# A change to a kernel

A Trainium2 kernel in Tile. Each change is traced through the code before it is run; then its result is given, and at the end why.

## The inputs

From the reference program:

~~~python
D_MODEL = 1024
BATCH = 1
SEQ = 512
DEPTH = 1
D_MIX = D_MODEL
D_GROUP = D_MIX // 4
HEAD_DIM = 64
N_HEADS = D_GROUP // HEAD_DIM
Q_BLOCK = 128
RWKV_LORA = 32
CONV_WIDTH = 4
LRU_C = 8.0
RMS_EPS = 1e-6
GN_EPS = 64e-5
N_RWKV_SHIFT = 3 * D_GROUP + 2 * RWKV_LORA
N_IN = 14 * D_GROUP + N_HEADS + 2 * RWKV_LORA
DEPTH_2 = 2
GRID_W = 64
CTX_LEN = 256
N_MIXERS = 4
GROUP_W = D_MODEL // N_MIXERS
MIX_W = N_MIXERS * GROUP_W
N_FOURIER = GROUP_W // HEAD_DIM
N_DIFF = GROUP_W // HEAD_DIM
DIFF_QK = HEAD_DIM // 2
DIFF_V = HEAD_DIM
N_NA = GROUP_W // HEAD_DIM
NA_KH_MAX = 8
NA_KW = 16
N_GMLP = GROUP_W // HEAD_DIM
CHUNK = 128
D_FF = 2816
CONV_W = 3
ROPE_BASE = 10000.0
EPS = 1e-6
IN_W = GROUP_W + 3 * GROUP_W + 3 * GROUP_W + 2 * GROUP_W
_drawn_inputs = setup_inputs
def setup_inputs(seed=0):
    out = dict(first_inputs(seed))
    for name, value in second_inputs(seed + 1).items():
        if name != "x":
            out[name + "_2"] = value
    return out
def setup_inputs(seed=0):
    import zlib
    import numpy as np
    out = dict(_drawn_inputs(seed))
    spreads = {}
    factors = {'rwkv_w2': 8.0,
     'rwkv_a0': 4.527,
     'rwkv_a2': 4.866,
     'rwkv_k_k': 4.205,
     'rwkv_k_a': 3.335,
     'rwkv_ln_g': 4.309,
     'rwkv_ln_b': 8.0,
     'lru_b_a': 8.0,
     'lru_b_x': 8.0,
     'g_mix_2': 8.0,
     'g_ffn_2': 6.663,
     'diff_qn_2': 8.0,
     'diff_kn_2': 8.0,
     'diff_lam_2': 8.0,
     'diff_subln_2': 64.0,
     'na_qn_2': 8.0,
     'na_kn_2': 8.0,
     'na_rpb_2': 64.0,
     'gmlp_norm_2': 8.0,
     'gmlp_b_2': 8.0,
     'ffn_conv_b_2': 7.089}
    for name, (base, spread) in spreads.items():
        noise = np.random.default_rng([zlib.crc32(name.encode()), seed]).standard_normal(out[name].shape)
        drawn = base * np.exp(spread * noise) if base else spread * noise
        out[name] = jnp.asarray(drawn.astype(out[name].dtype))
    for name, factor in factors.items():
        out[name] = (out[name] * factor).astype(out[name].dtype)
    return out
~~~

## The kernel

This version passes the check below. Parts that the changes do not touch are left out, as marked.

~~~python
import math
from contextlib import ExitStack, contextmanager
import numpy as np
import concourse.bass as bass
import concourse.tile as tile
from concourse import mybir
F32 = mybir.dt.float32
F32R = mybir.dt.float32r
BF16 = mybir.dt.bfloat16
AF = mybir.ActivationFunctionType
ALU = mybir.AluOpType
AX = mybir.AxisListType
P = 128
D = 1024
KT = 8
N = 512
NC_ = 256
G = 256
H = 4
DFF = 2816
NFF = 22
FF_CHUNKS = ((0, 6), (6, 6), (12, 5), (17, 5))
NEG = -1e30
KW0 = math.exp(-0.5)
RMS_EPS = 1e-6
GN_EPS = 64e-5
WIN0 = (0, 8, 24, 32)
OUT2 = (((2, 6, 7, 0, 1), (4, 5, 3)),) * 2
OUT_LATE = False
CON_STEPS = {4: "l", 7: "a", 9: "n"}
OUT1 = ((2, 3, 6, 7), (4, 5, 0, 1))
W_BUFS = dict(wr=3, wh=2, wl=2)
N_BUFS = 5
NORM_POOL = (6,)
FINAL_POOL = (1, 4, 6)
# ... lines 36 to 42 stand in the diff
SEQ_N = SEQ_E = SEQ_G = True
POOL_SPLIT = (("e1", "gm"), ())
M_BANKS = dict(dz=4, da="dz", nz=1, nf="nz", dt=1, nt="dt", ft="dt")
C1 = dict(norm_g=8, mu=7, w0=2, a0=2, k_k=2, k_a=2, r_k=2, ln_g=2, ln_b=2,
          conv0=2, conv1=2, conv2=2, conv3=2, conv_b=2, b_a=2, b_x=2, lam=2,
          final_g=8, b_forget=1)
C2 = dict(b_ada=48, g_mix=8, g_ffn=8, fc0=44, fc1=44, fc2=44, fcb=44, subln=1, nqn=1, nkn=1, gn=2)
R2 = dict(dqn=32, dkn=32, dlam=128)
def _offsets(spec):
    off, o = {}, 0
    for k, n in spec.items():
        off[k] = (o, n)
        o += n
    return off, o
C1_OFF, C1_N = _offsets(C1)
C2_OFF, C2_N = _offsets(C2)
R2_OFF, R2_N = _offsets(R2)
class Stream:
# ... lines 61 to 64 left out
class Kern:
    def __init__(self, ctx, tc, a, out, taps=None):
# ... lines 67 to 71 left out
        self.xp = pool("xp")
# ... lines 73 to 81 left out
    def nm(self, s="t"):
        self.uid += 1
        return f"{s}{self.uid}"
    @contextmanager
    def phase(self, name, banks, lanes):
        with self.tc.tile_pool(name="ps_" + name, bufs=1, space=bass.MemoryType.PSUM, reuse_waits="tile") as psp, \
                self.tc.tile_pool(name="wk_" + name, bufs=1, reuse_waits="tile") as work:
            self.psp, self.work, self.banks, self.lanes = psp, work, banks, lanes
            yield
    def ps(self, shape, tag):
        if tag == "ff":
            self.uid += 1
            tag = "mm" if self.uid % 4 == 0 else tag
        if isinstance(self.banks.get(tag), str):
            tag = self.banks[tag]
        if tag == "mm":
            return self.psm.tile(shape, F32, name=self.nm("ps"), tag="mm", bufs=2)
        return self.psp.tile(shape, F32, name=self.nm("ps"), tag=tag, bufs=self.banks[tag])
    def t2(self, n=512):
        if self.lane == "n":
            t = self.np.tile([P, 512], F32, name=self.nm("t2"), tag="t2", bufs=N_BUFS)
        else:
            t = self.work.tile([P, 512], F32, name=self.nm("t2"), tag="t2" + self.lane, bufs=self.lanes[self.lane])
        return t if n == 512 else t[:, :n]
    def small(self, shape, dt=F32, tag=None, bufs=8):
        return self.sm.tile(shape, dt, name=self.nm("sm"), tag=tag or "sm" + self.lane, bufs=bufs)
    def dma(self, out, in_):
        if out.dtype == F32R:
            out = out.bitcast(F32)
        if in_.dtype == F32R:
            in_ = in_.bitcast(F32)
        self.nc.sync.dma_start(out, in_)
# ... lines 114 to 116 left out
    def copy(self, out, in_):
        self.nc.any.tensor_copy(out, in_)
    def split(self, hi, lo, src, eng=None):
        self.nc.scalar.copy(hi, src)
        (eng or self.nc.vector).tensor_tensor(lo, src, hi.bitcast(F32), ALU.subtract)
    def weights(self, dram, nk):
        w, parts = nk * P, []
        for q in range(2):
            raw, hi, lo = (self.wtile(t, F32 if t == "wr" else F32R)[:, :w] for t in ("wr", "wh", "wl"))
            self.dma(raw, dram[:, q * w : (q + 1) * w])
            self.split(hi, lo, raw, self.weng)
            parts.append((hi, lo))
        return parts
    def wtile(self, tag, dt=F32):
        return self.wp.tile([P, 1024], dt, name=self.nm(tag), tag=tag, bufs=W_BUFS[tag])
    def proj_a(self, dram, rhs, evac, nk=KT, tag="mm", order=None):
        nc = self.nc
        parts = self.weights(dram, nk)
        for j in range(2):
            hi, lo = parts[j]
            acc = [self.ps([P, n], tag) for _, _, n in rhs]
            for q, k in enumerate(order or range(nk)):
                wh, wl = hi[:, k * P : (k + 1) * P], lo[:, k * P : (k + 1) * P]
                for s, (fh, fl, _) in enumerate(rhs):
                    nc.tensor.matmul(acc[s], wh, fh(k), start=(q == 0), stop=False)
                    nc.tensor.matmul(acc[s], wh, fl(k), start=False, stop=False)
                if not self.late:
                    for s, (fh, fl, _) in enumerate(rhs):
                        nc.tensor.matmul(acc[s], wl, fh(k), start=False, stop=(q == nk - 1))
            if self.late:
                for q, k in enumerate(order or range(nk)):
                    for s, (fh, fl, _) in enumerate(rhs):
                        nc.tensor.matmul(acc[s], lo[:, k * P : (k + 1) * P], fh(k), start=False, stop=(q == nk - 1))
            for s in range(len(rhs)):
                evac(j, s, acc[s])
    def proj_b(self, dram, groups, tag="mm", at=None, seq=False):
        nc = self.nc
        parts = self.weights(dram, KT)
        def step(bank, lhs, b, i, k, start, stop):
            fh, fl = lhs[2 * b + i]
            hi, lo = parts[k // 4]
            wh, wl = (t[:, (k % 4) * 256 : (k % 4 + 1) * 256] for t in (hi, lo))
# ... lines 159 to 161 left out
        if seq:
            for lhs, evac in groups:
                for b in range(len(lhs) // 2):
                    bank = self.ps([P, 2, 256], tag)
                    for i in range(2):
                        for k in range(KT):
                            step(bank, lhs, b, i, k, k == 0, k == KT - 1)
# ... lines 169 to 171 left out
        for lhs, evac, *t in groups:
            for b in range(len(lhs) // 2):
                banks.append((self.ps([P, 2, 256], t[0] if t else tag), lhs, b, evac))
        order = [(k,) for k in range(KT)] if at is not None else (range(4), range(4, KT))
        for ks in order:
            if at is not None and ks[0] in at:
                at[ks[0]]()
            for bank, lhs, b, evac in banks:
                for i in range(2):
                    for k in ks:
                        step(bank, lhs, b, i, k, k == 0 and i == 0, k == KT - 1 and i == 1)
                if at is None and ks[-1] == KT - 1:
                    evac(b, bank)
        if at is not None:
            for bank, lhs, b, evac in banks:
# ... lines 187 to 205 left out
    def consts(self):
        nc, cp, a = self.nc, self.cp, self.a
        self.c1 = self._ld(cp, "cols1", [P, C1_N])
        cc = cp.tile([P, KT, 2], F32, name="ccv")
        self.dma(cc, a["cc"])
# ... lines 211 to 220 left out
        sg = self.small([P, KT, 2], tag="sg", bufs=1)
        nc.scalar.activation(sg, cc, AF.Sigmoid)
        self.sc = cp.tile([P, KT, 32], F32, name="sc")
        nc.gpsimd.memset(self.sc, 0.0)
        nc.vector.tensor_tensor(self.sc[:, :, 0:2], cc, sg, ALU.mult)
        nc.scalar.activation(s1, s1, AF.Ln)
        nc.vector.tensor_scalar(s2, lam, -1.0, 0.0, ALU.mult, ALU.max)
        nc.vector.tensor_tensor(s2, s1, s2, ALU.subtract)
        nc.vector.tensor_scalar_mul(self.lam8, s2, 8.0)
    def consts2(self):
        nc, cp = self.nc, self.cp
        ld = lambda key, shape, src=None: self._ld(cp, key, shape, src)
        self.ident = ld("ident", [P, P])
        self.hsum = ld("hsum", [P, P])
        self.caus = cp.tile([P, 2, P], BF16, name="caus")
        self.identb = cp.tile([P, P], BF16, name="identb")
        nc.vector.tensor_copy(self.identb, self.ident)
        self.identr = cp.tile([P, P], F32R, name="identr")
        nc.vector.tensor_copy(self.identr, self.ident)
        self.cs64 = self._ld(cp, "cs64", [P, 256])
    def _ld(self, pool, key, shape, src=None, name=None):
        t = pool.tile(shape, F32, name=name or key)
        self.dma(t, self.a[key] if src is None else src)
# ... lines 244 to 247 left out
    def add_sq(self, s, k, key="ss", scale=1.0, first=None):
        sq = self.t2(s.n)
        self.nc.scalar.activation(sq, s.x[:, k, :], AF.Square, scale=scale)
        if (k == 0) if first is None else first:
# ... lines 252 to 263 left out
    def spread(self, s, r):
        tp = self.ps([P, s.n], self.ntag)
        for t in range(s.nt):
            self.nc.tensor.matmul(tp[:, t * P : (t + 1) * P], r[:, t : t + 1].to_broadcast([P, P]), self.ident,
                                  start=True, stop=True)
        out = self.t2(s.n)
        self.copy(out, tp)
# ... lines 271 to 278 left out
    def scale2(self, eng, out, x, col, r):
        if eng is self.nc.gpsimd:
# ... lines 281 to 284 left out
    def norm_split(self, s, gcol, hH, hL, mcol=None):
        nc = self.nc
        for k in range(KT):
            t = self.t2(s.n)
            self.scale2(nc.gpsimd if k in NORM_POOL else nc.vector, t, s.x[:, k, :], gcol(k), s.r)
            if mcol is None:
                self.split(hH[:, k, :], hL[:, k, :], t)
            else:
                nc.scalar.activation(hH[:, k, :], t, AF.Identity, bias=mcol(k))
                nc.vector.scalar_tensor_tensor(hL[:, k, :], t, mcol(k), hH[:, k, :].bitcast(F32),
                                               ALU.add, ALU.subtract)
    def xy(self, s):
        pool = self.xp if s.n == N else self.cxp
        return pool.tile([P, KT, s.n], F32, name=self.nm("xy"), tag="xy" + s.name, bufs=1)
    def load_x(self, s):
        s.x = self.xy(s)
        for k in range(0, KT, 2):
            self.dma(s.x[:, k : k + 2], s.xd[:, k : k + 2])
        for k in range(KT):
            self.add_sq(s, k)
    def store_x(self, s):
        s.xd = self.dp.tile([P, KT, s.n], F32, name=self.nm("xd"), tag="xd" + s.name, bufs=2)
        for k in range(0, KT, 2):
            self.dma(s.xd[:, k : k + 2], s.x[:, k : k + 2])
    def res(self, s, d):
        t = self.t2(s.n)
        self.dma(t, s.xd[:, d])
        return t
    def h_tiles(self, n, s="x"):
        pool = self.hp if n == N else self.cxp
        hH = pool.tile([P, KT, n], F32R, name=self.nm("hH"), tag="hH" + s, bufs=1)
        hL = pool.tile([P, KT, n], F32R, name=self.nm("hL"), tag="hL" + s, bufs=1)
        return hH, hL
    def transpose(self, out, in_):
        k = in_.partition_size() if hasattr(in_, "partition_size") else in_.shape[0]
        self.nc.tensor.transpose(out, in_, self.ident[:k, :k])
    def first_block(self, s, con, filler):
        nc, a = self.nc, self.a
        with self.phase("b1", dict(rw=3, at=2, ad=1), B_LANES):
# ... lines 324 to 327 left out
            self.dma(tmp, a["caus"])
# ... lines 329 to 335 left out
            steps = dict(rw=self.rwkv, ad=filler, fq=lambda: v.update(f=self.qkv(0, 1, 2, 0)), fo=lambda: self.fox(v["f"]),
                         sq=lambda: v.update(s=self.qkv(4, 5, 6, 2)), st=lambda: self.stick(v["s"]), lr=self.lru,
# ... lines 338 to 347 left out
        side = dict(l=lambda: self.load_x(con), a=lambda: self.rstd_a(con), n=con_norm)
# ... lines 349 to 361 left out
        for _ in self.out_split(s, a["wout1"], *OUT1, first, second, hook):
            pass
        self.tap("x1", s.x)
    def final_a(self, s):
# ... lines 366 to 368 left out
        for e, sums in enumerate((s.ss, s.sg)):
# ... lines 370 to 381 left out
    def final_norm(self, s):
        s.r1 = self.spread(s, s.r1)
        for k in range(KT):
# ... lines 385 to 388 left out
        for row, c in which:
# ... lines 390 to 395 left out
    def qkv(self, cq, ck, cv, row):
        nc, a = self.nc, self.a
        self.lane = "qkv"
        kt, v = ([self.t2() for _ in range(2)] for _ in range(2))
# ... lines 400 to 402 left out
        self.proj_a(a["win1"][ck], [self.hx], lambda j, s, acc: self.copy(kt[j], acc))
        self.proj_b(a["win1"][cv], [(self.lhs_x, lambda b, bank: self.copy(
# ... lines 405 to 407 left out
    def flip(self, p, nk, tag):
# ... lines 409 to 412 left out
        self.copy(pt[:, : nk * P], tp[:, : nk * P])
        return pt
    def pv_pair(self, pts, vals, g, out, grid=None, tag="at"):
        acc = self.ps([P, P], tag)
        for kt, v in enumerate(vals):
# ... lines 418 to 421 left out
        self.copy(out, acc if grid is None else grid(acc))
    def fox(self, qkv):
        nc = self.nc
        qp, kt, v = qkv
        self.lane = "at"
        for qt in range(4):
            nk = (qt + 1) * P
            pts = []
            for h in range(H):
                z = self.ps([P, 512], "at")
                nc.tensor.matmul(z[:, :nk], qp(h)[:, qt * P : (qt + 1) * P], kt(h)[:, :nk],
                                 start=True, stop=False)
                nc.tensor.matmul(z[:, :nk], self.sel[:, h : h + 1].to_broadcast([P, P]), self.cumr[:, :nk],
# ... lines 435 to 442 left out
                pts.append(self.flip(p, qt + 1, "at"))
# ... lines 444 to 446 left out
    def stick(self, qkv):
        nc = self.nc
        qp, kt, v = qkv
        self.lane = "at"
        for qt in range(4):
            nk = (qt + 1) * P
            pts = []
            for h in range(H):
                z = self.ps([P, 512], "at")
# ... lines 456 to 462 left out
                nc.vector.tensor_tensor_scan(keep[:, ::-1], keep[:, ::-1],
                                             self.zero.to_broadcast([P, nk]), 1.0, ALU.mult, ALU.add)
                nc.vector.tensor_tensor(beta[:, : nk - 1], beta[:, : nk - 1], keep[:, 1:nk], ALU.mult)
                pts.append(self.flip(beta, qt + 1, "at"))
# ... lines 467 to 469 left out
    def rwkv(self):
        nc, a = self.nc, self.a
        work = self.work
        self.lane = "rw"
        stmp = self.small([P, 4])
        self.dma(stmp, a["sel"])
        self.sel = self.small([P, 4], F32R, tag="sel", bufs=1)
        nc.vector.tensor_copy(self.sel, stmp)
        masks = work.tile([P, 704], BF16, name="masks")
        for i in (0, 352):
            t = self.t2(352)
            self.dma(t, a["masks"][:, i : i + 352])
            nc.vector.tensor_copy(masks[:, i : i + 352], t)
        gmask = masks[:, 0:256].rearrange("p (a t) -> p a t", a=2)
        lmask = masks[:, 256:704].rearrange("p (a t) -> p a t", a=7)
        lora = self.t2()
        self.dma(lora, a["lora"])
# ... lines 487 to 496 left out
        def ev_low(j, s, acc):
# ... lines 498 to 500 left out
            else:
# ... lines 502 to 511 left out
                self.cumr = self.work.tile([P, 512], F32R, name="cumr")
                nc.gpsimd.memset(self.cumr.bitcast(F32), 0.0)
                nc.scalar.activation(self.cumr[0:4, :], s1, AF.Copy, scale=-1.0)
                lo = self.t2()[0:4, :]
                nc.vector.scalar_tensor_tensor(self.cumr[32:36, :], s1, -1.0, self.cumr[0:4, :].bitcast(F32),
                                               ALU.mult, ALU.subtract)
# ... lines 518 to 523 left out
        pairs = [dict(hp=hp, r=fs["r", hp], k=fs["k", hp], v=fs["v", hp]) for hp in range(2)]
        for d in pairs:
            self.rwkv_operands(d, low["t"], lora)
        for d in pairs:
            self.rwkv_gram(d, gmask)
        self.rwkv_inverse(pairs, lmask)
        for d in pairs:
            self.rwkv_free(d)
        for b in range(4):
            for d in pairs:
                self.rwkv_block(d, b)
        for d in pairs:
            self.rwkv_finish(d)
    def rwkv_operands(self, d, low, lora):
# ... lines 538 to 540 left out
        t4 = lambda t: t.rearrange("p (b t) -> p b t", b=4)
# ... lines 542 to 545 left out
        ss = self.ps([P, N], "rw")
        nc.tensor.matmul(ss, self.hsum, sq, start=True, stop=True)
# ... lines 548 to 551 left out
        zw = self.ps([P, N], "rw")
# ... lines 553 to 555 left out
        za = self.ps([P, N], "rw")
# ... lines 557 to 560 left out
        on = self.ones
        for b in range(4):
            s = slice(b * P, (b + 1) * P)
            nc.vector.tensor_tensor_scan(cs[:, s], on, sg[:, s], 0.0, ALU.mult, ALU.add)
        mid = self.small([P, 4], tag="mid", bufs=2)
        fac = self.small([P, 4], tag="fac", bufs=2)
        nc.vector.tensor_copy(mid, t4(cs)[:, :, 63])
        nc.vector.tensor_tensor(fac, t4(cs)[:, :, 127], mid, ALU.subtract)
        nc.vector.tensor_tensor(fac[:, 0:3], fac[:, 0:3], mid[:, 1:4], ALU.add)
        nc.scalar.activation(fac, fac, AF.Exp, scale=-KW0)
        nc.vector.tensor_tensor(t4(cs), t4(cs), mid.rearrange("p (b o) -> p b o", o=1).to_broadcast([P, 4, P]),
                                ALU.subtract)
        nc.vector.tensor_tensor(sg, cs, sg, ALU.subtract)
# ... lines 574 to 586 left out
        bs = self.ps([P, N], "rw")
        nc.tensor.matmul(bs, self.hsum, bon, start=True, stop=True)
        nc.vector.tensor_tensor(bon, bs, v, ALU.mult)
        ar = self.work.tile([P, 4, 2, P], F32, name=self.nm("ar"), tag="ar", bufs=2)
        nc.gpsimd.tensor_tensor(ar[:, :, 0, :], t4(ea), t4(kk), ALU.mult)
        nc.gpsimd.tensor_tensor(ar[:, :, 1, :], t4(er), t4(r), ALU.mult)
        nc.vector.tensor_tensor(kk, kk, ra, ALU.mult)
        be = kk
        nc.vector.tensor_tensor(be, kk, eb, ALU.mult)
        ka = kt_
        nc.vector.tensor_tensor(ka, kt_, eb, ALU.mult)
        tok = {}
        for key, src in (("al", ar[:, :, 0]), ("be", t4(be)), ("ka", t4(ka)), ("v", t4(v))):
            tp = self.ps([P, N], "rw")
            for b in range(4):
                self.transpose(tp[:, b * P : (b + 1) * P], src[:, b])
            t = self.t2()
            self.copy(t, tp)
            tok[key] = t
        d.update(ar=ar, be=be, ka=ka, tok=tok, fac=fac, st=None,
                 tk=lambda key, h, b: tok[key][:, b * P + h * 64 : b * P + h * 64 + 64])
    def rwkv_gram(self, d, gmask):
# ... lines 609 to 621 stand in the diff
                    for i in range(2):
# ... lines 623 to 684 stand in the diff
        up, z, tk = d["up"], d["z"], d["tk"]
# ... lines 686 to 705 stand in the diff
            upz = self.ps([P, 2, 64], "rw")
            nc.tensor.matmul(upz, d["at"][:, b, :], st, start=True, stop=True)
# ... lines 708 to 731 stand in the diff
        y8 = yt.rearrange("p (g i) -> p g i", i=64)
        bc = lambda t: t.rearrange("p (g o) -> p g o", o=1).to_broadcast([P, 8, 64])
        mean = self.small([P, 8])
        nc.vector.reduce_sum(mean, y8, AX.X)
        nc.vector.tensor_scalar_mul(mean, mean, 1.0 / 64)
        nc.vector.tensor_tensor(y8, y8, bc(mean), ALU.subtract)
        sq = self.t2()
        nc.scalar.activation(sq, yt, AF.Square)
        var = self.small([P, 8])
        nc.vector.reduce_sum(var, sq.rearrange("p (g i) -> p g i", i=64), AX.X)
        rs = self.rstd_small(var, 1.0 / 64, GN_EPS)
        nc.vector.tensor_tensor(y8, y8, bc(rs), ALU.mult)
        tp = self.ps([P, N], "rw")
        for b in range(4):
            self.transpose(tp[:, b * P : (b + 1) * P], yt[:, b * P : (b + 1) * P])
        yo = self.t2()
        nc.scalar.activation(yo, tp, AF.Identity, bias=col("ln_b"), scale=col("ln_g"))
        y = self.y[:, 4 + hp, :]
        nc.vector.tensor_tensor(y, yo, y, ALU.add)
    def lru(self):
# ... lines 752 to 754 left out
        self.dma(lw, a["lruw"])
# ... lines 756 to 782 left out
            nc.vector.tensor_tensor_scan(self.y[:, 6 + j, :], av, ii, 0.0, ALU.mult, ALU.add)
        self.proj_a(a["win1"][13], [self.hx], ev)
    def col2(self, key, j=0):
        o, n = C2_OFF[key]
        return self.c2[:, o + j : o + j + 1]
    def row2(self, key):
        o, n = R2_OFF[key]
        return self.r2[:, o : o + n]
    def layer_consts(self, li):
        a, cp = self.a, self.lp
        self.c2 = cp.tile([P, C2_N], F32, name=self.nm("c2"), tag="c2", bufs=2)
        self.dma(self.c2, a["cols2"][li])
    def layer_rows(self, li):
        self.r2 = self.lp.tile([P, R2_N], F32, name=self.nm("r2"), tag="r2", bufs=1)
        self.dma(self.r2, self.a["rows2"][li])
    def ada(self, li):
        nc, a = self.nc, self.a
        self.lane = "n"
# ... lines 801 to 815 stand in the diff
            self.transpose(tp, row)
            o = C2_OFF["b_ada"][0] + 4 * g
            nc.vector.tensor_tensor(mod[:, 4 * g : 4 * g + 4, :], tp.rearrange("p (j c) -> p j c", c=32)[:, :, 0:2],
                                    self.c2[:, o : o + 4].rearrange("p (j o) -> p j o", o=1).to_broadcast([P, 4, 2]),
                                    ALU.add)
        return self.c2, mod, self.gain_mod(mod)
    def ada_rows(self, li):
        nc, a = self.nc, self.a
        mod = self.lp.tile([P, 48, 2], F32, name=self.nm("mod"), tag="mod", bufs=2)
        nc.gpsimd.memset(mod, 0.0)
        v = self.work.tile([P, 2, D], F32, name="cr")
        self.dma(v, a["ccr"])
        nc.scalar.activation(v, v, AF.Silu)
        for t in range(48):
            w = self.work.tile([P, D], F32, name=self.nm("wr"), tag="adw", bufs=2)
            self.dma(w, a["wadaT"][t])
            for i in range(2 if t < 16 else 1):
                out = self.work.tile([P, D], F32, name=self.nm("ado"), tag="ado", bufs=1)
                nc.vector.tensor_tensor_reduce(out, w, v[:, i], 1.0, 0.0, ALU.mult, ALU.add, mod[:, t, i : i + 1])
        o, n = C2_OFF["b_ada"]
        nc.vector.tensor_tensor(mod, mod, self.c2[:, o : o + n].rearrange("p (j o) -> p j o", o=1)
                                .to_broadcast([P, n, 2]), ALU.add)
        return self.c2, mod, self.gain_mod(mod)
    def gain_mod(self, mod):
        nc = self.nc
        g = self.lp.tile([P, 2, KT, 2], F32, name=self.nm("gmod"), tag="gmod", bufs=2)
        for q, (key, m) in enumerate((("g_mix", 1), ("g_ffn", 4))):
            o = C2_OFF[key][0]
            nc.vector.scalar_tensor_tensor(
                g[:, q], mod[:, m * 8 : m * 8 + 8, :], 1.0,
                self.c2[:, o : o + 8].rearrange("p (c o) -> p c o", o=1).to_broadcast([P, 8, 2]),
# ... lines 847 to 850 left out
    def modulated(self, s, q, m):
        s.hH, s.hL = self.h_tiles(s.n, s.name)
        g = self.gmod[:, q, :, s.idx]
        if s.r1 is not None:
            g = self.lp.tile([P, KT], F32, name=self.nm("gf"), tag="gf", bufs=1)
# ... lines 856 to 858 left out
    def second_block(self, lat, con):
        nc, tc, a = self.nc, self.tc, self.a
        for li in range(2):
# ... lines 862 to 865 left out
            with self.phase(f"m{li}", M_BANKS, M_LANES):
                self.mp = self.work
# ... lines 868 to 870 left out
                def side(*steps):
                    def run():
                        lane, self.lane, self.ntag = self.lane, "n", "nz"
                        for st in steps:
                            st()
# ... lines 876 to 891 left out
                at = ({K_A: side(na_)}, {K_B: side(nb_)})
                v = {}
                def d0():
                    v["d0"] = self.diff_first(li, d, [lat, con] if last else [con, lat], at, side(bufs))
# ... lines 896 to 907 left out
                def gm():
# ... lines 909 to 922 left out
            with self.phase(f"f{li}", dict(ff=6), {}):
                self.ffn(li, streams)
                self.tap(f"xo_{li}", lat.x)
                if last:
                    for k in range(0, KT, 2):
                        self.dma(self.out[:, k : k + 2], lat.x[:, k : k + 2])
# ... lines 929 to 933 left out
    def joint(self, tag, bufs, dt=F32, w=N + NC_, pool=None):
        return (pool or self.mp).tile([P, w], dt, name=self.nm(tag), tag=tag, bufs=bufs)
    def rhs(self, s):
        return (lambda k: s.hH[:, k, :], lambda k: s.hL[:, k, :], s.n)
    def lhs(self, s):
# ... lines 939 to 977 left out
    def out_split(self, s, dram, ra, rb, first, second, hook=lambda i: None):
# ... lines 979 to 981 left out
        def piece(o, ks):
            w = len(ks) * P
            raw, hi, lo = (self.wtile(t, F32 if t == "wr" else F32R)[:, :w] for t in ("wr", "wh", "wl"))
            self.dma(raw, dram[:, o : o + w])
            self.split(hi, lo, raw, self.weng)
            acc = self.ps([P, s.n], "mm")
            for q, k in enumerate(ks):
                wh, wl = hi[:, q * P : (q + 1) * P], lo[:, q * P : (q + 1) * P]
# ... lines 990 to 993 left out
        runs = [(d, ra, lambda d, acc: first(d, acc, False)) for d in ra] + [(d, rb, second) for d in ra] + \
            [(d, ra + rb, lambda d, acc: first(d, acc, True)) for d in rb]
        o = 0
        for i, (d, ks, ev) in enumerate(runs):
# ... lines 998 to 1005 left out
    def fourier(self, li, streams):
        nc, a = self.nc, self.a
        self.lane = "n"
        self.proj_a(a["win2a"][li, 0], [self.rhs(s) for s in streams],
                    lambda j, q, acc: self.copy(streams[q].y[:, j, :], acc))
        for s in streams:
            m = s.n // 2
            tabs = [self.wtile("wr")[:, : 4 * m] for _ in range(s.nt // 2)]
            for u, t in enumerate(tabs):
                self.dma(t, a["dft" + s.name][u])
            part = lambda tt, o, w: tabs[tt // 2][:, o + tt % 2 * w : o + (tt % 2 + 1) * w]
            for j in range(2):
                pf = [self.t2().rearrange("p (i d) -> p i d", i=2) for _ in range(s.nt // 2)]
                for t in range(s.nt // 2):
# ... lines 1020 to 1023 left out
                    self.copy(pf[t], pp)
                c = self.ps([P, m + 1], "mm")
                sn = self.ps([P, m - 1], "mm")
# ... lines 1027 to 1029 left out
                for tt in range(s.nt):
                    nc.tensor.matmul(sn, pf[tt // 2][:, tt % 2, P:256], part(tt, 2 * m + 2, m - 1),
                                     start=(tt == 0), stop=(tt == s.nt - 1))
                sb = self.t2(m)[:, 1:]
                nc.scalar.copy(sb, sn)
                y = s.y[:, j, :]
                nc.vector.tensor_tensor(y[:, 1:m], c[:, 1:m], sb, ALU.subtract)
                nc.vector.tensor_tensor(y[:, m + 1 : s.n][:, ::-1], c[:, 1:m], sb, ALU.add)
                nc.scalar.copy(y[:, 0 : m + 1 : m], c[:, 0 : m + 1 : m])
    def gmlp(self, li, streams):
        nc, a = self.nc, self.a
        self.lane = "n"
        self.proj_a(a["win2a"][li, 1], [self.rhs(s) for s in streams],
                    lambda j, q, acc: self.copy(streams[q].y[:, 6 + j, :], acc))
        ws = self.mp.tile([P, 512], F32, name=self.nm("gws"), tag="gws", bufs=1)
        self.dma(ws, a["gws"][li])
        bs = self.mp.tile([P, 256], F32, name=self.nm("gbs"), tag="gbs", bufs=1)
        self.dma(bs, a["gbs"][li])
        fs = []
        def evv(s):
            def ev(b, bank):
                f = self.t2()
                self.copy(f.rearrange("p (i d) -> p i d", i=2), bank)
                fs.append((s, b, f))
            return ev
        self.proj_b(a["win2b"][li, 6], [(self.lhs(s), evv(s), *TAG_G[s.idx]) for s in streams], seq=SEQ_G)
        for t in [f for _, _, f in fs[::-1]] + [s.y[:, 6:8, :] for s in streams]:
            nc.scalar.activation(t, t, AF.Gelu_apprx_tanh)
        for s, b, f in fs:
# ... lines 1059 to 1068 left out
            for j in range(2):
                nc.vector.scalar_tensor_tensor(t[:, j], acc[:, j], self.col2("gn", j),
                                               bs[:, j * P : (j + 1) * P].rearrange("p (o q) -> p o q", o=1)
                                               .to_broadcast([P, 2, P]), ALU.mult, ALU.add)
# ... lines 1073 to 1081 left out
    def head_scale(self, out, src, r, nh):
        w = src.shape[1] // nh
        self.nc.vector.tensor_tensor(out.rearrange("p (h d) -> p h d", h=nh), src.rearrange("p (h d) -> p h d", h=nh),
                                     r.rearrange("p (h o) -> p h o", o=1).to_broadcast([P, nh, w]), ALU.mult)
    def diff_setup(self, li, lat, con, ctx_out):
        nc = self.nc
        self.lane = "d"
        dp = self.work
# ... lines 1090 to 1097 left out
        nc.vector.tensor_tensor(lam, es[:, 0:1], es[:, 1:2], ALU.subtract)
# ... lines 1099 to 1103 left out
        sn = dp.tile([P, 4, 2, 32], F32, name=self.nm("rsn"), tag="rsn", bufs=1)
        bc = lambda x, w: x.rearrange("p (o d) -> p o d", o=1).to_broadcast([P, 4, w])
        for q in range(2):
            self.dma(cs[:, :, q], self.a["rope"][:, 0])
            self.dma(sn[:, :, q], self.a["rope"][:, 1])
            nc.vector.tensor_tensor(cs[:, :, q], cs[:, :, q], bc(gains[:, q], 32), ALU.mult)
            for e in range(2):
                half = sn[:, :, q, e * 16 : e * 16 + 16]
# ... lines 1112 to 1118 left out
        return dict(lat=lat, con=con, qs=qs, nlam=nlam, sub=sub, gains=gains, cs=cs, sn=sn, va=va)
    def diff_heads(self, d, s, b, bank, out=None):
        nc = self.nc
        cs, sn, gains = d["cs"], d["sn"], d["gains"]
# ... lines 1123 to 1126 left out
        o = self.t2() if out is None or s is d["lat"] else out
        h4 = lambda x: x.rearrange("p (a h d) -> p a h d", a=4, h=4)
        bc = lambda x, w: x.rearrange("p t a (o d) -> p (t a) o d", o=1).to_broadcast([P, 4, 4, w])
        if s is d["lat"]:
            tt = slice(2 * b, 2 * b + 2)
            nc.gpsimd.tensor_tensor(h4(o), h4(t), bc(cs[:, tt], 32), ALU.mult)
            t2 = self.t2()
            for e in range(2):
                nc.vector.tensor_tensor(h4(t2)[:, :, :, e * 16 : e * 16 + 16],
                                        h4(t)[:, :, :, (1 - e) * 16 : (1 - e) * 16 + 16],
                                        bc(sn[:, tt, :, e * 16 : e * 16 + 16], 16), ALU.mult)
            eih = lambda x, dims: x.rearrange("p (" + dims + " d) -> p e i d", e=2, i=2)
            dst = t if out is None else out
            nc.vector.tensor_tensor(eih(dst, "e i"), eih(o, "i e"), eih(t2, "i e"), ALU.add)
            return dst
        for i in range(2):
            hh = lambda x, dims: x.rearrange("p (" + dims + " h d) -> p i e h d", e=2, i=2, h=4)[:, i]
            nc.gpsimd.tensor_tensor(hh(o, "e i"), hh(t, "i e"), gains.rearrange("p a (o d) -> p a o d", o=1)
                                    .to_broadcast([P, 2, 4, 32]), ALU.mult)
        return o
    def diff_stack(self, d, s, b, o, ks, qst):
        nc = self.nc
        w = slice(s.off + b * 256, s.off + b * 256 + 256)
        for e, (dst, hs) in enumerate(((qst, slice(0, 2)), (ks, slice(0, 3, 2)))):
# ... lines 1151 to 1153 left out
            st = self.work.tile([P, 8, 3, 32], F32R, name=self.nm("hl"), tag="hl", bufs=2)
            nc.scalar.copy(st[:, :, hs], src.to_broadcast([P, 8, 2, 32]))
            nc.vector.tensor_tensor(st[:, :, 2 - e], src[:, :, 0], st[:, :, 0].bitcast(F32), ALU.subtract)
            for m in range(0, 4, 2):
                tp = self.ps([P, 2, 256], "dt")
                for j in range(2):
                    for i in range(2):
                        nc.tensor.matmul(tp[0:96, j, i * P : (i + 1) * P],
                                         st[:, 4 * i + m + j].rearrange("p a d -> p (a d)"), self.identr,
                                         start=True, stop=True)
                self.copy(dst[0:96, m : m + 2, w], tp[0:96])
    def diff_operands(self):
        ks, qst = (self.work.tile([P, 4, N + NC_], F32R, name=self.nm(t), tag=t, bufs=1) for t in ("ks", "qst"))
        self.nc.gpsimd.memset(ks[96:99].bitcast(F32), 1.0)
        return ks, qst
    def diff_first(self, li, d, order, at, bufs):
# ... lines 1170 to 1172 left out
        for q, s in enumerate(order):
            def evqk(b, bank, s=s):
                self.diff_stack(d, s, b, self.diff_heads(d, s, b, bank), ks, qst)
            def evv(b, bank, s=s):
                t = s.off // P + 2 * b
                self.copy(va[:, t : t + 2], bank)
            self.proj_b(a["win2b"][li, 0], [(self.lhs(s), evqk)], at={} if q else at[0])
            if q:
                bufs()
            self.proj_b(a["win2b"][li, 2], [(self.lhs(s), evv)], tag=TAG_V[q], at=None if q else at[1])
# ... lines 1183 to 1232 left out
        nm = sum(s.nt for s in qs)
# ... lines 1234 to 1455 left out
    runs = [(d, ra) for d in ra] + [(d, rb) for d in ra] + [(d, ra + rb) for d in rb]
# ... lines 1457 to 1460 left out
def _win1(w):
    z = lambda n: np.zeros((D, n), w.dtype)
    c = lambda o, n=G: w[:, o : o + n]
    rw = 2052
# ... lines 1465 to 1529 left out
    row = np.concatenate([np.asarray(src[k]).reshape(-1) for k in R2])
# ... lines 1531 to 1545 left out
def _arrays2(i):
# ... lines 1547 to 1560 left out
    up = i["ffn_up_2"].reshape(2, D, 2, NFF, P).transpose(0, 1, 3, 2, 4).reshape(2, D, 2 * DFF)
# ... lines 1562 to 1568 left out
    gb = i["gmlp_b_2"].reshape(2, 2, 2, P)
    a["gbs"] = np.stack([np.repeat(b.transpose(1, 0, 2), 64, axis=0).reshape(P, 256) for b in gb])
    return a
def _const2():
# ... lines 1573 to 1581 left out
    for name, n in (("x", N), ("c", NC_)):
        q = np.arange(n)
        ang = 2.0 * np.pi * (np.outer(q, q) % n) / n
        sc = 1.0 / math.sqrt(64 * n)
# ... lines 1586 to 1627 left out
        block.instructions = ins
# ... lines 1629 to 1657 left out
~~~

## The check

Each version is built for the chip and then run in the instruction-level simulator with its race detector on. The run must end, and the outputs must be finite and agree with the reference within bounds. A version can fail by a data race, a semaphore race, a deadlock, NaN or inf, wrong values, a read of memory that it has not written, or a refusal by the build. The simulator fills memory that was never written with NaN and refuses most reads of bytes that still belong to an earlier tile. Tile gives a tile its slot at its first write; tiles of one tag take their slots in the order in which the code first writes them, while other ready work may be reordered; a deadlock over slots is found when the kernel is built.

## Change 1, to the kernel above

~~~diff
--- before.py
+++ after.py
@@ -36,7 +36,7 @@
 K_A, K_B = 2, 3
 B_ORDER = "rw sq st fq lr g4 g2 g6 ad fo g0"
 M_ORDER = ("d0 e1 a0 n0 na d1 a1 fo gm", "d0 a0 n0 e1 d1 a1 na gm fo")
-B_LANES = dict(rw=29, at=4, qkv=5)
+B_LANES = dict(rw=20, at=4, qkv=5, wa=4)
 M_LANES = dict(d=7, na=4)
 TAG_V = ("dz", "dz")
 TAG_N, TAG_E, TAG_G = ((), ()), ((), ()), ((), ())
@@ -609,13 +609,12 @@
         nc = self.nc
         ar, be, ka, tk = d["ar"], d["be"], d["ka"], d["tk"]
         t4 = lambda t: t.rearrange("p (b t) -> p b t", b=4)
-        d["gb"] = [self.work.tile([P, 4, 2, P], F32, name=self.nm("gb"), tag="gb", bufs=4) for _ in range(2)]
-        d["gk"] = [t4(self.t2()) for _ in range(2)]
-        z = d["z"] = self.t2().rearrange("p (b h i) -> p b h i", b=4, h=2)
+        gb = d["gb"] = self.work.tile([P, 8, 2, P], F32, name=self.nm("gb"), tag="gb", bufs=2)
+        z, yk = (self.t2().rearrange("p (b h i) -> p b h i", b=4, h=2) for _ in range(2))
         gm = gmask.rearrange("p (o a) t -> p o a t", o=1).to_broadcast([P, 2, 2, P])
         for h in range(2):
             c = slice(h * 64, h * 64 + 64)
-            ga = t4(self.t2())
+            ga, gk = t4(self.t2()), t4(self.t2())
             for src in (be, ka):
                 for b in range(0, 4, 2):
                     g = self.ps([P, 2, 2, P], "rw")
@@ -623,62 +622,70 @@
                         nc.tensor.matmul(g[:, i], src[c, (b + i) * P : (b + i + 1) * P], ar[c, b + i],
                                          start=True, stop=True)
                     if src is be:
-                        nc.vector.tensor_tensor(d["gb"][h][:, b : b + 2], g, gm, ALU.mult)
+                        nc.vector.tensor_tensor(gb[:, 4 * h + b : 4 * h + b + 2], g, gm, ALU.mult)
                     else:
-                        for o, m in ((ga, 0), (d["gk"][h], 1)):
+                        for o, m in ((ga, 0), (gk, 1)):
                             nc.vector.tensor_tensor(o[:, b : b + 2], g[:, :, m],
                                                     gmask[:, m : m + 1].to_broadcast([P, 2, P]), ALU.mult)
-            zp = self.ps([P, 4, 64], "rw")
-            for b in range(4):
-                nc.tensor.matmul(zp[:, b], ga[:, b], tk("v", h, b), start=True, stop=True)
-            nc.scalar.copy(z[:, :, h], zp)
+            zp = self.ps([P, 2, 4, 64], "rw")
+            for e, m in enumerate((ga, gk)):
+                for b in range(4):
+                    nc.tensor.matmul(zp[:, e, b], m[:, b], tk("v", h, b), start=True, stop=True)
+            nc.scalar.copy(z[:, :, h], zp[:, 0])
+            nc.scalar.copy(yk[:, :, h], zp[:, 1])
+        kv = self.work.tile([P, 3, 64], F32, name=self.nm("kv"), tag="kv", bufs=2)
+        kp = self.ps([P, 3, 64], "rw")
+        for b in range(3):
+            for h in range(2):
+                nc.tensor.matmul(kp[h * 64 : h * 64 + 64, b], tk("ka", h, b), tk("v", h, b), start=True, stop=True)
+        nc.vector.tensor_tensor(kv, kp, d["fac"][:, 0:3].rearrange("p (b o) -> p b o", o=1).to_broadcast([P, 3, 64]),
+                                ALU.mult)
+        d.update(z=z, yk=yk, kv=kv)
     def rwkv_inverse(self, pairs, lmask):
         nc = self.nc
-        halves = (slice(0, 64), slice(64, 128))
-        c4 = lambda x: x.to_broadcast([P, 4, 64])
-        t4 = lambda t: t.rearrange("p (b t) -> p b t", b=4)
-        two = lambda: self.t2().rearrange("p (h b t) -> p h b t", h=2, b=4)
-        idc = c4(lmask[:, 6:7])
+        lo, hi = halves = (slice(0, 64), slice(64, 128))
+        c8 = lambda x: x.to_broadcast([P, 8, 64])
+        t8 = lambda: self.t2().rearrange("p (u t) -> p u t", u=8)
+        idc = c8(lmask[:, 6:7])
         def prod(lhs, rhs):
-            out = self.ps([P, 4, 64], "rw")
-            for b in range(4):
+            out = self.ps([P, 8, 64], "rw")
+            for u in range(8):
                 for q in halves:
-                    nc.tensor.matmul(out[q, b], lhs[q, b], rhs(q, b), start=True, stop=True)
+                    nc.tensor.matmul(out[q, u], lhs[q, u], rhs(q, u), start=True, stop=True)
             return out
-        heads = []
         for d in pairs:
-            cu, cl, gd = two(), two(), two()
-            d["up"] = [t4(self.t2()) for _ in range(2)]
-            for h in range(2):
-                nc.gpsimd.memset(d["up"][h][64:128, :, 0:64], 0.0)
-                for q in halves:
-                    nc.gpsimd.tensor_copy(gd[q, h], d["gb"][h][q, :, 0, q])
-                heads.append((d["gb"][h], d["up"][h], cu[:, h], cl[:, h], gd[:, h]))
+            d["cu"], d["cl"], d["gd"] = t8(), t8(), t8()
+            d["up"] = self.work.tile([P, 8, P], F32, name=self.nm("up"), tag="up", bufs=2)
+            nc.gpsimd.memset(d["up"][64:128, :, 0:64], 0.0)
+            for q in halves:
+                nc.gpsimd.tensor_copy(d["gd"][q], d["gb"][q, :, 0, q])
         for l in range(6):
-            for gb, up, cuh, clh, gd in heads:
-                an, xx = (t[:, i] for t in (two(),) for i in range(2))
-                nc.gpsimd.tensor_tensor(an, gd, c4(lmask[:, l : l + 1]), ALU.mult)
+            for d in pairs:
+                cu, cl = d["cu"], d["cl"]
+                an = t8()
+                nc.gpsimd.tensor_tensor(an, d["gd"], c8(lmask[:, l : l + 1]), ALU.mult)
                 if l == 0:
-                    nc.vector.tensor_tensor(cuh, idc, an, ALU.subtract)
-                    nc.vector.tensor_tensor(clh, idc, prod(an, lambda q, b: self.ident[q, q]), ALU.subtract)
+                    nc.vector.tensor_tensor(cu, idc, an, ALU.subtract)
+                    nc.vector.tensor_tensor(cl, idc, prod(an, lambda q, u: self.ident[q, q]), ALU.subtract)
                     continue
-                self.copy(xx, prod(an, lambda q, b: clh[q, b]))
-                tx = prod(cuh, lambda q, b: xx[q, b])
-                px = prod(xx, lambda q, b: cuh[q, b])
-                nc.vector.tensor_tensor(clh, clh, tx, ALU.subtract)
-                nc.vector.tensor_tensor(cuh, cuh, px, ALU.subtract)
-        lo, hi = halves
-        for gb, up, cuh, clh, _ in heads:
+                xx = t8()
+                self.copy(xx, prod(an, lambda q, u: cl[q, u]))
+                tx = prod(cu, lambda q, u: xx[q, u])
+                px = prod(xx, lambda q, u: cu[q, u])
+                nc.vector.tensor_tensor(cl, cl, tx, ALU.subtract)
+                nc.vector.tensor_tensor(cu, cu, px, ALU.subtract)
+        for d in pairs:
+            cu, cl, gb, up = d["cu"], d["cl"], d["gb"], d["up"]
             for q in halves:
-                nc.gpsimd.tensor_copy(up[q, :, q], cuh[q])
-            xp = self.ps([P, 4, 64], "rw")
-            for b in range(4):
-                nc.tensor.matmul(xp[hi, b], gb[lo, b, 0, hi], clh[lo, b], start=True, stop=True)
-            xx = two()[:, 0]
+                nc.gpsimd.tensor_copy(up[q, :, q], cu[q])
+            xp = self.ps([P, 8, 64], "rw")
+            for u in range(8):
+                nc.tensor.matmul(xp[hi, u], gb[lo, u, 0, hi], cl[lo, u], start=True, stop=True)
+            xx = t8()
             self.copy(xx[hi], xp[hi])
-            px = self.ps([P, 4, 64], "rw")
-            for b in range(4):
-                nc.tensor.matmul(px[lo, b], xx[hi, b], cuh[hi, b], start=True, stop=True)
+            px = self.ps([P, 8, 64], "rw")
+            for u in range(8):
+                nc.tensor.matmul(px[lo, u], xx[hi, u], cu[hi, u], start=True, stop=True)
             nc.scalar.activation(up[lo, :, hi], px[lo], AF.Copy, scale=-1.0)
     def rwkv_free(self, d):
         nc = self.nc
@@ -686,20 +693,24 @@
         up0 = self.ps([P, 4, 2, 64], "rw")
         for h in range(2):
             for b in range(4):
-                nc.tensor.matmul(up0[:, b, h], up[h][:, b], z[:, b, h], start=True, stop=True)
+                nc.tensor.matmul(up0[:, b, h], up[:, 4 * h + b], z[:, b, h], start=True, stop=True)
         d["u0"] = self.t2().rearrange("p (b h i) -> p b h i", b=4, h=2)
         nc.scalar.activation(d["u0"], up0, AF.Copy, scale=-1.0)
         atp = self.ps([P, 4, P], "rw")
         for h in range(2):
             for b in range(4):
-                nc.tensor.matmul(atp[h * 64 : h * 64 + 64, b], tk("al", h, b), up[h][:, b], start=True, stop=True)
+                nc.tensor.matmul(atp[h * 64 : h * 64 + 64, b], tk("al", h, b), up[:, 4 * h + b], start=True, stop=True)
         d["at"] = self.t2().rearrange("p (b t) -> p b t", b=4)
         nc.scalar.activation(d["at"], atp, AF.Copy, scale=-1.0)
         d["yt"] = self.t2()
+        d["sn"] = [self.work.tile([P, P], F32, name=self.nm("sn"), tag="sn", bufs=6) for _ in range(3)]
+        for sn in d["sn"]:
+            nc.gpsimd.memset(sn, 0.0)
     def rwkv_block(self, d, b):
         nc, work = self.nc, self.work
-        tok, tk, fac, st, u0 = d["tok"], d["tk"], d["fac"], d["st"], d["u0"]
+        tk, fac, st, u0, kv = d["tk"], d["fac"], d["st"], d["u0"], d["kv"]
         y4 = d["yt"].rearrange("p (b h i) -> p b h i", b=4, h=2)
+        halves = (slice(0, 64), slice(64, 128))
         if st is None:
             u = u0[:, 0]
         else:
@@ -708,24 +719,25 @@
             u = work.tile([P, 2, 64], F32, name=self.nm("u"), tag="u", bufs=3)
             nc.vector.tensor_tensor(u, u0[:, b], upz, ALU.add)
         if b < 3:
-            s = slice(b * P, (b + 1) * P)
-            sp = self.ps([P, P], "rw")
-            nc.tensor.matmul(sp, tok["be"][:, s], u, start=True, stop=False)
-            nc.tensor.matmul(sp, tok["ka"][:, s], tok["v"][:, s], start=False, stop=True)
-            sn = work.tile([P, P], F32, name=self.nm("sn"), tag="sn", bufs=5)
-            if st is None:
-                nc.vector.scalar_tensor_tensor(sn, sp, fac[:, b : b + 1], self.hsum, ALU.mult, ALU.mult)
-            else:
-                nc.vector.tensor_tensor(sn, st, sp, ALU.add)
-                nc.vector.scalar_tensor_tensor(sn, sn, fac[:, b : b + 1], self.hsum, ALU.mult, ALU.mult)
+            base, f = kv[:, b], fac[:, b : b + 1]
+            if st is not None:
+                base = work.tile([P, 64], F32, name=self.nm("sb"), tag="sb", bufs=2)
+                for q in halves:
+                    nc.vector.scalar_tensor_tensor(base[q], st[q, q], f[q], kv[q, b], ALU.mult, ALU.add)
+            sp = self.ps([P, 64], "rw")
+            for h, q in enumerate(halves):
+                nc.tensor.matmul(sp[q], tk("be", h, b), u[:, h], start=True, stop=True)
+            sn = d["sn"][b]
+            for q in halves:
+                nc.vector.scalar_tensor_tensor(sn[q, q], sp[q], f[q], base[q], ALU.mult, ALU.add)
             d["st"] = sn
         yp = self.ps([P, 2, 64], "rw")
         for h in range(2):
-            nc.tensor.matmul(yp[:, h], d["gk"][h][:, b], tk("v", h, b), start=(h == 0), stop=False)
-            nc.tensor.matmul(yp[:, h], d["gb"][h][:, b, 1, :], u[:, h], start=False, stop=(h == 1 and st is None))
+            nc.tensor.matmul(yp[:, h], d["gb"][:, 4 * h + b, 1, :], u[:, h], start=(h == 0),
+                             stop=(h == 1 and st is None))
         if st is not None:
             nc.tensor.matmul(yp.rearrange("p h i -> p (h i)"), d["ar"][:, b, 1, :], st, start=False, stop=True)
-        nc.scalar.copy(y4[:, b], yp)
+        nc.vector.tensor_tensor(y4[:, b], yp, d["yk"][:, b], ALU.add)
     def rwkv_finish(self, d):
         nc, hp, yt = self.nc, d["hp"], d["yt"]
         col = lambda key: self.col1(key, hp)
@@ -801,15 +813,12 @@
         mod = self.lp.tile([P, 48, 2], F32, name=self.nm("mod"), tag="mod", bufs=2)
         for g in range(12):
             acc = self.ps([P, P], "ad")
-            for k0 in range(0, KT, 2):
-                w = self.wtile("wr")
-                self.dma(w.rearrange("p (k c) -> p k c", k=2), a["wada"][g, k0 : k0 + 2].rearrange("k p c -> p k c"))
-                for i in range(2):
-                    k = k0 + i
-                    for j in range(4):
-                        nc.tensor.matmul(acc[32 * j : 32 * j + 32, :], self.sc[:, k, :],
-                                         w[:, i * 512 + j * P : i * 512 + (j + 1) * P],
-                                         start=(k == 0), stop=(k == KT - 1))
+            for k in range(KT):
+                w = self.work.tile([P, 512], F32, name=self.nm("wa"), tag="wa", bufs=self.lanes["wa"])
+                self.dma(w, a["wada"][g, k])
+                for j in range(4):
+                    nc.tensor.matmul(acc[32 * j : 32 * j + 32, :], self.sc[:, k, :], w[:, j * P : (j + 1) * P],
+                                     start=(k == 0), stop=(k == KT - 1))
             row = self.work.tile([P, P], F32, name=self.nm("row"), tag="row", bufs=1)
             self.copy(row, acc)
             tp = self.ps([P, P], "ad")
~~~

### Trace

**Step 1. Hunks in order.**
- `B_LANES`: tag `t2rw` goes from 29 to 20 slots of 2 KiB; a new key `wa=4` appears.
- `rwkv_gram`: `gb` becomes one `[P, 8, 2, P]` tile per pair (2 slots instead of 4 half-size ones). `gk` becomes temporary, `yk` and `kv` are new, and `zp` fills a whole bank.
- `rwkv_inverse`: both heads go into one 8-unit tile; `up` moves to its own tag with 2 slots.
- `rwkv_free`: new `up` indexing, and three zeroed `sn` tiles per pair, 6 slots.
- `rwkv_block`: the state update is split by head, `sb` is new, and the value term comes from `yk`.
- `ada`: weight tiles move from `wr` to `work` tag `wa`, one `k` at a time.

**Step 2. Do 20 `t2rw` slots suffice?** If program order never holds more than 20 live tiles, some order always completes. At gram of pair 0, `be`, `ka` and four `tok` tiles are live per pair: 12. `z`, `yk`, `ga`, `gk` make 16. On trip h=1 new `ga`, `gk` replace those last read by the first `zp` matmuls: 16 again. After gram, `ka`, `v` and the two operand tiles have had their last reads, since `rwkv_block` no longer reads `tok["ka"]` or `tok["v"]`. Pair 1's gram then holds pair 0's `al`, `be`, `z`, `yk` plus 6+4 of its own: 14.

**Step 3. Inverse and later.** Carried over: 4 per pair, so 8. `cu`, `cl`, `gd` for two pairs add 6, giving 14. `an` and `xx` make 16, and the next pair's `an` can wait for a release. In `rwkv_free`, `u0`, `at`, `yt` for two pairs add 6, while the `cu/cl/gd` tiles are finished. Even with `z` and `al` kept, that is 14. `rwkv_finish` adds `sq` and `yo`. All fit.

**Step 4. Operands, where part of the code is left out.** For pair 1 the printed names give 6 tiles of pair 0, then `r`, `k`, `v`, `kk`, `ra`, `cs`, `sg`, `ea`, `er`, `eb`, `kt_`: 17 if none of these share a tile, and `bon` makes 18. For pair 0, six `fs` tiles, `lora` and `low` make 8, and the nine of `kk, ra, cs, sg, ea, er, eb, kt_, bon` make 17. The temporaries of lines 542–560 and 574–586 are not printed, so a peak above 20 is not shown, only not excluded.

**Step 5. Space.** Freed: 9 × 2048 = 18432 B. Added: `wa` 4 × 2048 = 8192, `up` 2 × 4096 = 8192, `kv` 2 × 768 = 1536, one more `sn` of 512, `sb` 2 × 256 = 512: 18944 B. `gb` is 2 × 8192 against 4 × 4096, unchanged. The growth is 512 B per partition; the phase's total cannot be formed from the printed lines.

**Step 6. Is `lanes["wa"]` present wherever `ada` runs?** `acc = self.ps([P, P], "ad")` needs a bank entry `ad`, and among the printed phases only `b1` has one; that phase gets `B_LANES`. The lookup succeeds. `a["wada"][g, k]` was formerly `"k p c -> p k c"` with c=512, so one `k` is `[P, 512]`. At k=0 four matmuls start four separate quadrants; at k=7 they stop. Each column slice `j * P` matches the old `i * 512 + j * P`.

**Step 7. Gram banks and groups.** `zp` is 2·4·64 = 512 fp32, exactly one 2 KiB bank. Every matmul in it is a single start/stop over its own columns; a later start clears bits, not data, as the Trainium skill's PSUM page states, so earlier results stay. `kp` is 192 columns; h=0 writes partitions 0–63 and h=1 64–127, each contracting over 128 tokens. All of `kp` is written before the multiply by `fac[:, 0:3]`. That multiply has one PSUM input and one SBUF input, legal on the vector engine.

**Step 8. Inverse indices.** u = 4h+b. First u=0, middle u=4 (h=1, b=0), last u=7: `gb[:, 4 * h + b : ...]` fills pairs 0–1, 2–3, 4–5, 6–7, so all eight are written. `prod` fills `[P, 8, 64]`, one bank, with row half q writing partition half q: different quadrants, so the two row tiles never meet in one bank × quadrant. `tx` and `px` hold two of three `rw` banks until subtracted, and the bank of `xx`'s product is released by the copy.

**Step 9. Is all of `up` written?** The memset covers the lower left, the two copies the diagonal blocks, and `up[lo, :, hi]` the upper right. `xp` and `px` are each half written, but only `xp[hi]` and `px[lo]` are read, and only `xx[hi]` feeds the last product.

**Step 10. State algebra.** Old: (st + beᵀu + kaᵀv)·f masked by `hsum`. New: `base = st*f + kv` with `kv = f*kaᵀv`, then `sp*f + base`. At b=0, `base = kv[:, 0]`. At b=1 and b=2, `st[q, q]` has the previous diagonal blocks. These agree as long as `hsum` is one on the head blocks, which its use as a head-sum matrix fits. The off-diagonal blocks must be zero because `matmul(upz, d["at"][:, b, :], st)` reads all 128 rows: `nc.gpsimd.memset(sn, 0.0)` supplies them, and Tile orders that write before the vector writes and the PE read.

**Step 11. Operand starts and slots there.** For q = 64–128, `st[q, q]`, `f[q]`, `kv[q, b]`, `base[q]` all start at partition 64, so no two SBUF inputs differ in quadrant. `sn` needs 3 × 2 = 6 slots and has 6. `fac`, with two slots, is allocated once per pair. `sb` has two slots, each tile dead after the update that follows it.

**Step 12. Does `yp` still start correctly?** h=0 has start, which clears the bank's bits; h=1 without start then overwrites its own columns. The `st` matmul adds on both. TensorE writes land in issue order per the PSUM page, and Tile keeps queue order within a bank. At b=0, `st` is None and h=1 stops. The evacuation adds `yk[:, b]`, which holds gkᵀv for both heads from `zp[:, 1]`. The removed `gk` matmul is thus replaced once, not twice.

**Step 13. Weighing.** No certain fault was met. Remaining risks are the unprinted operand temporaries against 20 slots and 512 B of growth. The riskiest new access is the full read of `sn` by PE after block-only updates, closed by the memset in `rwkv_free`. The forecast is that this version passes.

Verdict before the run: it passes the check (chance of passing: 84 in 100).

### Result

The version passed the check. It also gave the right result on a Trainium2 chip.

## Why change 1 passed

A near version failed with a data race:

~~~text
PsumBankConflict: PSUM bank conflict (core 0): PE WRITE(ps252_1558) and the earlier PE WRITE(ps252_1558) both use PSUM bank 2, partitions 0-31, and nothing orders them: the earlier instruction is PE instruction #1208 and engine PE is only synchronized with PE instructions through #1200. PSUM collision: two Tensor Engine matmuls from different row tiles (stationary operands at SBUF partitions 0 and 64, tiling mode 64x128) write the same PSUM bank quadrant (partitions 0-127 and 0-127) without ordering. The PE array runs different row tiles of one tiling mode concurrently; on trn2 this is NRT error 1004 (PSUM_COLLISION) at 4 or more fp32 columns per matmul and silently wrong sums at 1-2 columns [cut]
~~~

From that version to this one (the hunks that bear on the fault; 2 others are left out):

~~~diff
--- before.py
+++ after.py
@@ -704,4 +704,7 @@
         nc.scalar.activation(d["at"], atp, AF.Copy, scale=-1.0)
         d["yt"] = self.t2()
+        d["sn"] = [self.work.tile([P, P], F32, name=self.nm("sn"), tag="sn", bufs=6) for _ in range(3)]
+        for sn in d["sn"]:
+            nc.gpsimd.memset(sn, 0.0)
     def rwkv_block(self, d, b):
         nc, work = self.nc, self.work
@@ -713,25 +716,26 @@
         else:
             upz = self.ps([P, 2, 64], "rw")
-            for h, q in enumerate(halves):
-                nc.tensor.matmul(upz[:, h], d["at"][q, b, :], st[q], start=True, stop=True)
+            nc.tensor.matmul(upz, d["at"][:, b, :], st, start=True, stop=True)
             u = work.tile([P, 2, 64], F32, name=self.nm("u"), tag="u", bufs=3)
             nc.vector.tensor_tensor(u, u0[:, b], upz, ALU.add)
         if b < 3:
-            if st is None:
-                base = kv[:, 0]
-            else:
+            base, f = kv[:, b], fac[:, b : b + 1]
+            if st is not None:
                 base = work.tile([P, 64], F32, name=self.nm("sb"), tag="sb", bufs=2)
-                nc.vector.scalar_tensor_tensor(base, st, fac[:, b : b + 1], kv[:, b], ALU.mult, ALU.add)
+                for q in halves:
+                    nc.vector.scalar_tensor_tensor(base[q], st[q, q], f[q], kv[q, b], ALU.mult, ALU.add)
             sp = self.ps([P, 64], "rw")
             for h, q in enumerate(halves):
                 nc.tensor.matmul(sp[q], tk("be", h, b), u[:, h], start=True, stop=True)
-            sn = work.tile([P, 64], F32, name=self.nm("sn"), tag="sn", bufs=4)
-            nc.vector.scalar_tensor_tensor(sn, sp, fac[:, b : b + 1], base, ALU.mult, ALU.add)
+            sn = d["sn"][b]
+            for q in halves:
+                nc.vector.scalar_tensor_tensor(sn[q, q], sp[q], f[q], base[q], ALU.mult, ALU.add)
             d["st"] = sn
         yp = self.ps([P, 2, 64], "rw")
-        for h, q in enumerate(halves):
-            nc.tensor.matmul(yp[:, h], d["gb"][:, 4 * h + b, 1, :], u[:, h], start=True, stop=(st is None))
-            if st is not None:
-                nc.tensor.matmul(yp[:, h], d["ar"][q, b, 1, :], st[q], start=False, stop=True)
+        for h in range(2):
+            nc.tensor.matmul(yp[:, h], d["gb"][:, 4 * h + b, 1, :], u[:, h], start=(h == 0),
+                             stop=(h == 1 and st is None))
+        if st is not None:
+            nc.tensor.matmul(yp.rearrange("p h i -> p (h i)"), d["ar"][:, b, 1, :], st, start=False, stop=True)
         nc.vector.tensor_tensor(y4[:, b], yp, d["yk"][:, b], ALU.add)
     def rwkv_finish(self, d):
~~~

The easiest place to break was the state read in `rwkv_block`. With a state of one head per partition half, each head's product would contract over 64 rows only. The near version did that: `nc.tensor.matmul(upz[:, h], d["at"][q, b, :], st[q], start=True, stop=True)` has stationary operands at partitions 0 and 64 and writes all 128 output partitions of one bank. Its `yp` loop did the same with `d["ar"][q, b, 1, :]`. The message names that pattern: row tiles at 0 and 64, mode 64x128, one bank. Which of the two lines made `ps252_1558` is not printed, but the `upz` line is met first, since `yp` needs the `u` computed from `upz`.

The rule stands in the message and in the Trainium skill's PSUM page: different row tiles of one tiling mode must not write one bank × quadrant unordered.

Here `nc.tensor.matmul(upz, d["at"][:, b, :], st, start=True, stop=True)` contracts over all 128 partitions, one row tile, and so does the `ar` product. That is right only because `sn` is block-diagonal: `nc.gpsimd.memset(sn, 0.0)` zeroes it and only `sn[q, q]` is updated. In `prod`, row halves remain, but each writes its own partition half, `out[q, u]`.

The trace in hindsight. The forecast was right. Step 10 decided it for values: the memset closes the full-height read of `st`. Step 8 tested row tiles against bank quadrants, but only for `prod`; the `upz` and `yp` products, where the near version failed, were never tested for it, and step 12 leaned on issue order, which does not protect different row tiles of one tiling mode.

Step 3's total of 14 holds: its eight carried tiles are `al`, `be`, `z` and `yk` of each pair, and `u0`, `at`, `yt` for two pairs add six.

Step 4 rested on left-out lines. The pass settles its doubt about 20 slots and step 5's about space.

To carry over. When a change splits a matmul's contraction into partition halves, or merges the halves again, check whether products from different row tiles write the same PSUM bank and quadrant; if the halves are merged over a block-diagonal operand, check who writes its zero blocks.
